# A change to a kernel

A Trainium2 kernel in raw Bass. Each change is traced through the code before it is run; then its result is given, and at the end why.

## The inputs

From the reference program:

~~~python
D_MODEL = 1024
BATCH = 1
SEQ = 256
DEPTH = 2
N_MIXERS = 3
D_FF = 2816
N_SUB = 3
EPS = 1e-6
A_HEADS = 8
A_DK = D_MODEL // A_HEADS
A_DV = D_MODEL // A_HEADS
A_CHUNK = 64
B_HEADS = 8
B_DH = D_MODEL // (2 * B_HEADS)
B_ROT = B_DH // 4
ROPE_THETA = 500000.0
Q_BLOCK = 128
C_WIDTH = 3
N_A = (DEPTH + 2) // N_MIXERS
N_B = (DEPTH + 1) // N_MIXERS
N_C = DEPTH // N_MIXERS
HEAD_DIM = 64
NSA_HEADS = 8
NSA_KV_GROUPS = 2
NSA_HPG = NSA_HEADS // NSA_KV_GROUPS
NSA_WIDTH = NSA_HEADS * HEAD_DIM
KV_WIDTH = NSA_KV_GROUPS * HEAD_DIM
CMP_BLOCK = 32
CMP_STRIDE = 16
CMP_HIDDEN = 128
SEL_BLOCK = 64
SEL_TOPK = 16
WINDOW = 512
GM_GROUPS = 8
GM_CHUNK = 128
GM_WIDTH = GM_GROUPS * HEAD_DIM
N_BRANCH = 2
ROPE_THETA_2 = 10000.0
NEG = -1e30
FORCE = 1e4
IN_SIZES = [NSA_WIDTH, 6 * KV_WIDTH, 3 * NSA_HEADS, 2 * GM_WIDTH, D_MODEL, D_MODEL]
IN_WIDTH = sum(IN_SIZES)
IN_SPLITS = np.cumsum(IN_SIZES)[:-1].tolist()
_drawn_inputs = setup_inputs
def setup_inputs(seed=0):
    out = dict(first_inputs(seed))
    for name, value in second_inputs(seed + 1).items():
        if name != "x":
            out[name + "_2"] = value
    return out
def setup_inputs(seed=0):
    import zlib
    import numpy as np
    out = dict(_drawn_inputs(seed))
    spreads = {}
    factors = {'a_onorm': 4.339,
     'b_qk_g': 5.111,
     'b_subln': 54.256,
     'cmp_pe_2': 52.242,
     'gm_ln_g_2': 61.268,
     'gm_ln_b_2': 69.567,
     'gm_bs_2': 46.308,
     'cmp_w1_2': 3.975,
     'cmp_w2_2': 3.597,
     'ffn_w_in_2': 3.253,
     'ffn_w_out_2': 3.278}
    for name, (base, spread) in spreads.items():
        noise = np.random.default_rng([zlib.crc32(name.encode()), seed]).standard_normal(out[name].shape)
        drawn = base * np.exp(spread * noise) if base else spread * noise
        out[name] = __import__('jax').numpy.asarray(drawn.astype(out[name].dtype))
    for name, factor in factors.items():
        out[name] = (out[name] * factor).astype(out[name].dtype)
    return out
~~~

## The kernel

This version passes the check below. Parts that the changes do not touch are left out, as marked.

~~~python
import math
from contextlib import ExitStack
import concourse.bass as bass
from concourse import mybir
F32 = mybir.dt.float32
F32R = mybir.dt.float32r
I32 = mybir.dt.int32
ACT = mybir.ActivationFunctionType
ALU = mybir.AluOpType
AX = mybir.AxisListType.X
P = 128
S = 256
NT = S // P
D = 1024
ND = D // P
# ... lines 16 to 19 left out
RING = 3
ADA_RING = 2
START_RING = 5
ARENA = 13312
MODS = 9 * ND
EPS = 1e-6
NEG = -1e30
NCMP = (S - 32) // 16 + 1
LAMBDA_INIT = 0.8 - 0.6 * math.exp(-0.3)
TWO_PI = 2.0 * math.pi
PI_A = 6.28125
PI_B = math.floor((TWO_PI - PI_A) * 2 ** 19) / 2 ** 19
PI_C = TWO_PI - PI_A - PI_B
C_ID = 0
# ... lines 34 to 42 stand in the diff
C_SIN = C_COS + NT * 32
C_CCOS = C_SIN + NT * 32
C_CSIN = C_CCOS + 32
C_FREQ = C_CSIN + 32
C_END = C_FREQ + 16
N_CONST = 2
# ... lines 49 to 55 stand in the diff
PIECES_C = (whole((512, 0)) + whole((1024,), 280) + whole((1816, 1304, 2328, 2840, 3352, 3864))
            + [(k0, C_IN + h * 512, 512) for h in range(2) for k0 in (0, 4)]
            + [(k0, C_OUT + h * 512, 512) for k0 in (0, 4) for h in range(2)])
class Tally:
    def __init__(self, **credits):
        self.n, self.i, self.per = dict(credits), None, {}
    def next(self, sem, by=1):
        name = label(sem)
        self.n[name] = self.n.get(name, 0) + by
        per = self.per.get(name, 0) if self.i is not None else 0
        return self.i * per + self.n[name] if per else self.n[name]
    def enter(self, i, per):
        self.i, self.per, self.before = i, {label(s): k for s, k in per}, dict(self.n)
# ... lines 69 to 76 left out
def bc(ap, shape):
    return ap.broadcast_to(shape)
def build(nc, T, out, upto=99):
    with ExitStack() as ctx:
        def sb(name, shape, dt=F32):
            return ctx.enter_context(nc.sbuf_tensor(name, shape, dt))
        def sem(name):
            return ctx.enter_context(nc.semaphore(name))
        PY = ctx.enter_context(nc.psum_tensor("PY", [P, 4, 512], F32))
        GU = ctx.enter_context(nc.psum_tensor("GU", [P, 2, 512], F32))
        TM = ctx.enter_context(nc.psum_tensor("TM", [P, 2, 512], F32))
# ... lines 88 to 94 left out
        xH = sb("xH", [P, ND, S], F32R)
        xL = sb("xL", [P, ND, S], F32R)
# ... lines 97 to 102 left out
        cst = sb("cst", [P, C_END])
        M = sb("M", [P, ARENA])
# ... lines 105 to 110 left out
        vb = sb("vb", [P, P])
# ... lines 112 to 128 left out
        modf = M[:, 0:2 * D].rearrange("p (t d s) -> p t d s", t=NT, d=ND)
        diag = M[:, 2 * D:2 * D + NT * P].rearrange("p (t s) -> p t s", t=NT)
        start_ = [M[:, ARENA - (n + 1) * PIECE:ARENA - n * PIECE] for n in range(START_RING)]
        PT = PY[:, :, :].rearrange("p (t b) (d s) -> p t (b d) s", t=NT, s=P)
        xH2 = xH[:, :, :].rearrange("p (b d) s -> p b (d s)", d=2)
# ... lines 134 to 145 stand in the diff
        vB = M[:, 6 * D:8 * D].rearrange("p (t n) -> p t n", t=NT)
        p_ = [M[:, n * D:(n + 1) * D].rearrange("p (m s) -> p m s", s=S) for n in (8, 9)]
        a_ = [M[:, (20 + n) * 512:(21 + n) * 512].rearrange("p (h s) -> p h s", s=S) for n in range(2)]
        aT = [M[:, (22 + n) * 512:(23 + n) * 512] for n in range(2)]
        rot = M[:, 24 * 512:25 * 512].rearrange("p (n t g d) -> p n t g d", n=4, t=NT, g=8)
        on_ = [M[:, n * D:(n + 1) * D] for n in range(NT)]
# ... lines 152 to 187 left out
        st8 = sb("st8", [P, 4, 32])
        GUf = GU[:, :, :].rearrange("p b n -> p (b n)")
        PAf = PY[:, 0:2, :].rearrange("p b n -> p (b n)")
        PBf = PY[:, 2:4, :].rearrange("p b n -> p (b n)")
        TMf = TM[:, :, :].rearrange("p b n -> p (b n)")
# ... lines 193 to 196 left out
        s_raw = [sem(f"s_raw{i}") for i in range(RING)]
        s_high = sem("s_high")
        s_split = sem("s_split")
        s_eaten = sem("s_eaten")
# ... lines 201 to 221 left out
        s_xl = sem("s_xl")
# ... lines 223 to 230 left out
        s_ht = sem("s_ht")
        s_hh = sem("s_hh")
        s_hl = sem("s_hl")
        s_out = sem("s_out")
        s_readA = sem("s_readA")
# ... lines 236 to 244 stand in the diff
        s_o = sem("s_o")
        s_sq = sem("s_sq")
        s_hvar = sem("s_hvar")
        s_hsd = sem("s_hsd")
# ... lines 249 to 273 left out
        s_on = sem("s_on")
        s_ot = sem("s_ot")
        ADA_FIRST = 4
        MIXER_CHUNKS = (14, 15)
# ... lines 278 to 287 left out
        def _(sp):
            t = Tally()
            def load(src, words=PIECE):
                slot = t.next("piece") % RING
                sp.wait_ge(s_split, t.next(s_split))
                for g in range(2):
                    half = slice(g * words // 2, (g + 1) * words // 2)
                    sp.dma_start(raw[:, slot, half], src[:, half]).then_inc(s_raw[slot], 16)
# ... lines 296 to 315 left out
            def load_spatial(i):
                sp.dma_start(ws_, T["gm_ws"][i].rearrange("t (g s) -> t g s", s=P)).then_inc(s_gm, 16)
                for k, name in enumerate(("gm_ln_g_2", "gm_ln_b_2")):
                    sp.dma_start(ln_[:, k, :], T[name][i].unsqueeze(0).broadcast_to([P, 512])).then_inc(s_gm, 16)
# ... lines 320 to 328 stand in the diff
                        load_compression(l - 2)
                    if l > 1 and n == 7:
# ... lines 331 to 339 stand in the diff
                if n > START_RING:
                    sp.wait_ge(s_startfree, n - START_RING)
                sp.dma_start(start_[slot], T["ada_t"][2 * c + q]).then_inc(s_start[slot], 16)
            def load_cond(k):
                sp.dma_start(cond[:, :], T["cond"][k:k + 1, :].broadcast_to([P, D])).then_inc(s_cond, 16)
            def load_ada(c, q):
                v = T["ada_t"].rearrange("(c q) p n -> q p c n", q=2)
                slot = t.next("ada") % ADA_RING
                sp.wait_ge(s_adafree, t.next(s_adafree))
                sp.dma_start(ada[:, slot, :], v[q, :, bass.ds(c, 1), :].rearrange("p c n -> p (c n)")
                             ).then_inc(s_ada[slot], 16)
            def late_constants():
                sp.dma_start(cst[:, P:C_END], T["table"][:, P:C_END]).then_inc(s_late, 16)
# ... lines 353 to 393 left out
            sp.dma_start(ident, T["table"][:, C_ID:C_ID + P]).then_inc(s_const, 16)
# ... lines 395 to 418 left out
        def _(act):
            t = Tally(done=RING)
            def cut(words=PIECE, early=0):
                slot, to = t.next("piece") % RING, t.next("weights") % RING
                act.wait_ge(s_raw[slot], t.next(s_raw[slot], 32))
                act.wait_ge(s_eaten, t.next(s_eaten) - early)
                act.activation(wH[:, to, 0:words], raw[:, slot, 0:words], ACT.Copy).then_inc(s_high, 1)
# ... lines 426 to 430 left out
            def root_table():
                act.activation(st[:, 7:8], ones[:, :], ACT.Sqrt)
# ... lines 433 to 446 left out
            def norm(l, j, before):
# ... lines 448 to 451 left out
                for i in range(NT):
# ... lines 453 to 461 left out
                    def modulate(b):
                        for d in (2 * b, 2 * b + 1):
                            ins = act.activation(modf[:, i, d, :], PT[:, i, d, :], ACT.Identity,
                                                 bias=mod[:, m + d:m + d + 1], scale=scl[:, d:d + 1])
# ... lines 466 to 484 left out
            def hidden_high():
                act.wait_ge(s_ht, t.next(s_ht))
                act.activation(hH[:, :, :].rearrange("p f s -> p (f s)"), TM[:, 0, :], ACT.Copy).then_inc(s_hh, 1)
            def silu_tile(i):
                if i == 0:
                    act.wait_ge(s_up, t.next(s_up))
                else:
                    act.wait_ge(s_eaten, t.next("done", 2))
                act.activation(sh[:, 0, i, :], GU[:, i, 0:CF], ACT.Silu).then_inc(s_silu, 1)
            def high_tile(i):
                act.wait_ge(s_ht, t.next(s_ht))
                toks = slice(i * P, (i + 1) * P)
                act.activation(hHt[:, :, :] if i else hH[:, :, toks],
                               TM[:, 0, :].rearrange("p (f s) -> p f s", f=2)[:, :, toks], ACT.Copy).then_inc(s_hh, 1)
            def ffn(l, j, before):
# ... lines 500 to 520 left out
                act.activation(gT[0:rows, :], TM[0:rows, 1, 0:P], ACT.Copy).then_inc(s_grow, 1)
# ... lines 522 to 537 left out
            def head_norm(src, dst):
                act.wait_ge(s_o, t.next(s_o))
                act.activation(dst, src, ACT.Square).then_inc(s_sq, 1)
            def head_root(n):
                act.wait_ge(s_hvar, t.next(s_hvar))
                act.activation(st8[:, 1, 0:n], st8[:, 0, 0:n], ACT.Sqrt).then_inc(s_hsd, 1)
            def evacuate(dst, src, func=ACT.Copy):
                act.wait_ge(s_eaten, t.next("done", 2))
                act.activation(dst, src, func).then_inc(s_readA, 1)
            def chained(instruction):
                instruction.then_inc(s_act, 1)
                act.wait_ge(s_act, t.next(s_act))
# ... lines 550 to 595 stand in the diff
                act.activation(xH2[:, b, :], PY[:, b, :], ACT.Copy).then_inc(s_xh, 1)
            def exponentials(u, width):
                act.wait_ge(s_max, t.next(s_max))
                for m in range(4):
                    ins = act.activation(p_[u % 2][:, m, 0:width], p_[u % 2][:, m, 0:width], ACT.Exp,
                                         bias=stu[:, u % 2, m:m + 1], accum_out=stu[:, u % 2, 4 + m:5 + m])
                ins.then_inc(s_exp, 1)
            def weights_out(u, width):
                act.wait_ge(s_at, t.next(s_at))
                act.activation(aT[u % 2][:, 0:width], TM[:, u % 2, 0:width], ACT.Copy).then_inc(s_aT, 1)
            def diff():
# ... lines 607 to 612 left out
                for c in range(4):
                    banks = GUf if c % 2 == 0 else PAf
                    act.wait_ge(s_eaten, t.next("done", 2))
                    act.activation(sq_, banks, ACT.Square).then_inc(s_sq, 1)
# ... lines 617 to 619 left out
                    act.wait_ge(s_ot, t.next(s_ot))
                    dst = (qT if c < 2 else kT)[:, 4 * (c % 2):4 * (c % 2) + 4, :].rearrange("p h s -> p (h s)")
                    act.activation(dst, TMf, ACT.Copy).then_inc(s_aT, 1)
# ... lines 623 to 641 left out
            def turned(dst, src):
                act.wait_ge(s_ot, t.next(s_ot))
                act.activation(dst, src, ACT.Copy).then_inc(s_aT, 1)
            def nsa(l):
# ... lines 646 to 649 left out
                act.wait_ge(s_ot, t.next(s_ot))
                src = TMf.rearrange("p (j g q n two) -> p j two n g q", j=2, g=2, q=16, two=2)
# ... lines 652 to 744 left out
        def _(dve):
            t = Tally(done=RING)
            def chained(instruction):
                instruction.then_inc(s_dve, 1)
                dve.wait_ge(s_dve, t.next(s_dve))
            def cut(words=PIECE):
                slot, to = t.next("piece") % RING, t.next("weights") % RING
                dve.wait_ge(s_high, t.next(s_high))
                dve.tensor_tensor(wL[:, to, 0:words], raw[:, slot, 0:words], wH[:, to, 0:words],
                                  ALU.subtract).then_inc(s_split, 1)
# ... lines 755 to 772 left out
            def ada_store(c, free, count):
                dve.wait_ge(free, count)
                at = 4 * c
# ... lines 776 to 798 left out
            def chunk(c):
                ada_products(0)
                ada_products(1)
                ada_store(c, s_adafree, t.next(s_adafree, 2))
# ... lines 803 to 855 left out
            def hidden_low():
                dve.wait_ge(s_hh, t.next(s_hh))
                dve.tensor_tensor(hL[:, :, :].rearrange("p f s -> p (f s)"), TM[:, 0, :],
                                  hH[:, :, :].rearrange("p f s -> p (f s)"), ALU.subtract).then_inc(s_hl, 1)
            def hidden_tile(i):
                dve.wait_ge(s_silu, t.next(s_silu))
                dve.tensor_tensor(sh[:, 1, i, :], sh[:, 0, i, :], GU[:, i, CF:2 * CF], ALU.mult).then_inc(s_h, 1)
            def low_tile(i):
                dve.wait_ge(s_hh, t.next(s_hh))
                toks = slice(i * P, (i + 1) * P)
                dve.tensor_tensor(hLt[:, :, :] if i else hL[:, :, toks],
                                  TM[:, 0, :].rearrange("p (f s) -> p f s", f=2)[:, :, toks],
                                  hHt[:, :, :] if i else hH[:, :, toks], ALU.subtract).then_inc(s_hl, 1)
# ... lines 869 to 911 left out
            def head_norm(src, groups, width, spread, sq):
                dve.wait_ge(s_sq, t.next(s_sq))
                chained(dve.tensor_reduce(st8[:, 2, 0:groups], sq, AX, ALU.add))
                dve.tensor_scalar(st8[:, 0, 0:groups], st8[:, 2, 0:groups], 1.0 / width, EPS,
                                  ALU.mult, ALU.add).then_inc(s_hvar, 1)
                dve.wait_ge(s_hsd, t.next(s_hsd))
                chained(dve.reciprocal(st8[:, 3, 0:groups], st8[:, 1, 0:groups]))
                chained(dve.tensor_tensor(spread, src, bc(st8[:, 3, 0:groups].unsqueeze(2), [P, groups, width]),
                                          ALU.mult))
# ... lines 921 to 954 stand in the diff
                    mask = cst[:, C_LEVEL + (n - 1) * P:C_LEVEL + n * P].bitcast(I32)
                    ins = dve.copy_predicated(att, bc(mask.unsqueeze(1), [P, 8, P]), src)
                else:
# ... lines 958 to 1014 stand in the diff
            def lambda_and_angles():
                prod = wrap[:, :, :, :].rearrange("p a t n -> p (a t n)")
                for n in range(2):
                    at = 2 * P + n * P
                    chained(dve.tensor_tensor(vb2[:, at:at + 64], vb2[:, at:at + 64], vb2[:, at + 64:at + P], ALU.mult))
                    chained(dve.tensor_reduce(lam[:, n:n + 1], vb2[:, at:at + 64], AX, ALU.add))
# ... lines 1021 to 1039 left out
            def mask_and_max(u, tile, banks):
                dve.wait_ge(s_score, t.next(s_score))
                src, dst, width = banks.rearrange("p (m s) -> p m s", s=S), p_[u % 2], P * (tile + 1)
# ... lines 1043 to 1072 left out
            def diff():
# ... lines 1074 to 1076 left out
                q4 = qk_.rearrange("p (t g n) -> p t g n", t=NT, n=64)
                shape = [P, NT, 8, 8]
                for c in range(4):
                    banks = GUf if c % 2 == 0 else PAf
# ... lines 1081 to 1114 left out
            def keys_rotated(src, branch):
                x4 = src.rearrange("p t (g n) -> p t g n", g=2)
                shape, d = [P, NT, 2, 32], kd_[:, branch]
# ... lines 1118 to 1135 left out
            def nsa(l):
# ... lines 1137 to 1174 left out
                shape = [NCMP, 2, 32]
# ... lines 1176 to 1205 left out
                at = 2 * ND + 12 * ND + (l - 2) * 8
# ... lines 1207 to 1266 left out
            def out_norm(tile):
                by_head = lambda a: a.rearrange("p (g n) -> p g n", n=P)
# ... lines 1269 to 1314 left out
        def _(pe):
# ... lines 1316 to 1372 left out
            def down_last(i):
                a = slice(i * P, (i + 1) * P)
                for h in range(2):
# ... lines 1376 to 1380 left out
                    ins.then_inc(s_eaten if i and h else s_y, 1)
# ... lines 1382 to 1385 left out
            def ffn(l, j):
# ... lines 1387 to 1397 left out
                pe.wait_ge(s_split, t.next(s_split))
# ... lines 1399 to 1401 left out
                token_tile(GU[:, 1, :], 0, slot, 1).then_inc(s_eaten, 1)
# ... lines 1403 to 1411 left out
                pe.transpose(TM[0:rows, 1, 0:P], gcol[:, 0:rows], ident).then_inc(s_gt, 1)
# ... lines 1413 to 1418 left out
                pe.wait_ge(s_split, t.next(s_split))
                token_tile(GU[:, 0, :], 1, ups, 0).then_inc(s_up, 1)
                pe.wait_ge(s_split, t.next(s_split))
# ... lines 1422 to 1425 left out
                token_tile(GU[:, 1, :], 1, ups, 1).then_inc(s_eaten, 1)
                pe.wait_ge(s_split, t.next(s_split))
# ... lines 1428 to 1431 left out
                down_tile(1, downs, False).then_inc(s_eaten, 1)
                pe.wait_ge(s_hl, t.next(s_hl))
                down_last(1)
            def token_tile(bank, q, slot, i, width=512, tiles=(0, ND - 1)):
                for k in range(4):
                    d = 4 * q + k
                    a, b = slice(i * P, (i + 1) * P), slice(k * width, (k + 1) * width)
                    ins = times_three([bank], xH[:, d, a], xL[:, d, a], [wH[:, slot, b]], [wL[:, slot, b]],
                                      d == tiles[0], d == tiles[1])
                return ins
            def by_token(banks, q, width=512, tiles=(0, ND - 1)):
                slot = t.next("piece") % RING
# ... lines 1444 to 1453 stand in the diff
                        o = banks[:, n * S:(n + 1) * S]
                        pe.matmul(o, wH[:, slot, w], xH[:, d, :], start=(d == 0 and n % 2 == 0), stop=False,
                                  skip_group_check=True)
# ... lines 1457 to 1463 stand in the diff
                slots = [t.next("piece") % RING for _ in range(2)]
                for i in range(NT):
                    for h in range(2):
                        if i == 0:
# ... lines 1468 to 1533 stand in the diff
                banks = (PAf if double and u % 2 else PBf).rearrange("p (m s) -> p m s", s=S)
                if u > double:
                    pe.wait_ge(s_scored, t.next(s_scored))
                for n, h in enumerate(heads):
                    for c in range(2):
                        r = slice(c * 64, (c + 1) * 64)
# ... lines 1540 to 1549 left out
            def diff():
                norm_and_first()
                A, B = [GU[:, i, :] for i in range(NT)], [PY[:, i, :] for i in range(NT)]
                keys = lambda h: kT[:, h, :]
                heads = lambda u: (2 * (u % 4), 2 * (u % 4) + 1)
                for c in range(1, 6):
                    if c > 1:
                        pe.wait_ge(s_readD, t.next(s_readD))
# ... lines 1558 to 1563 left out
                pe.wait_ge(s_readA, t.next(s_readA, 2))
                scores(1, 0, keys, heads(1))
                for u in range(8):
# ... lines 1567 to 1570 left out
                    if u == 4:
                        pe.wait_ge(s_readD, t.next(s_readD))
# ... lines 1573 to 1578 left out
                    if u % 4 == 3:
                        ins.then_inc(s_o, 1)
                t.next(s_scored, 2)
                pe.wait_ge(s_readD, t.next(s_readD))
                pe.wait_ge(s_on, t.next(s_on, 2))
                for d in range(ND):
                    for i in range(NT):
                        ins = pe.transpose(PYt[:, d, i * P:(i + 1) * P], on_[i][:, d * P:(d + 1) * P], ident)
                    if d % 2:
                        ins.then_inc(s_ot, 1)
                pe.wait_ge(s_xl, t.next(s_xl, 4))
# ... lines 1590 to 1608 left out
            def nsa(l):
                norm_and_first()
                A, B = [GU[:, i, :] for i in range(NT)], [PY[:, i, :] for i in range(NT)]
                def chunk(banks, width=512):
                    for q in range(2):
                        by_token([b[:, 0:width] for b in banks], q, width)
# ... lines 1615 to 1665 left out
                for i in range(NT):
                    for h in range(4):
                        for c in range(2):
                            r = slice(c * 64, (c + 1) * 64)
                            at = 64 * i + 16 * h
# ... lines 1671 to 1691 left out
                for u in range(8):
# ... lines 1693 to 1696 left out
                    for m in range(4):
                        for k in range(tile + 1):
                            dst = TMf[:, (2 * m + k) * P:(2 * m + k + 1) * P] if tile else \
# ... lines 1700 to 1702 left out
                    if 1 <= u <= 6:
                        if u % 2:
                            pe.wait_ge(s_readA, t.next(s_readA))
# ... lines 1706 to 1714 left out
                    if u % 4 == 3:
                        ins.then_inc(s_o, 1)
                pe.wait_ge(s_scored, t.next(s_scored))
                pe.wait_ge(s_readA, t.next(s_readA, 3))
                turn_tiles(PBf, lambda i, d: yo_[:, i, d * P:(d + 1) * P])
                pe.wait_ge(s_xl, t.next(s_xl, 2))
# ... lines 1721 to 1727 left out
                pe.wait_ge(s_xl, t.next(s_xl))
# ... lines 1729 to 1732 left out
                pe.wait_ge(s_xl, t.next(s_xl))
                project_last(1)
            pe.sem_inc(s_eaten, RING)
# ... lines 1736 to 1745 left out
def table():
    import numpy as np
    a = np.zeros((P, C_END), np.float32)
    p = np.arange(P)
# ... lines 1750 to 1756 stand in the diff
                                                       & (p[:, None] // m % 2 == 0) & (p[None, :] // m % 2 == 1))
    ends = np.arange(NCMP) * 16 + 31
    token = np.arange(S)
    seen = (ends[None, :] <= token[:, None]).reshape(NT, P, NCMP).transpose(1, 0, 2).reshape(P, -1)
    a[:, C_CMPM:C_CMPM + NT * NCMP] = seen
    a[:, C_CMPN:C_CMPN + NT * NCMP] = np.where(seen, 0.0, NEG)
    inv = np.float32(1.0) / (10000.0 ** (np.arange(0, 64, 2) / 64)).astype(np.float32)
    for at, f in ((C_COS, np.cos), (C_SIN, np.sin)):
        v = f((token.astype(np.float32)[:, None] * inv[None, :]).astype(np.float64))
        a[:, at:at + NT * 32] = v.reshape(NT, P, 32).transpose(1, 0, 2).reshape(P, -1)
    for at, f in ((C_CCOS, np.cos), (C_CSIN, np.sin)):
# ... lines 1768 to 1813 left out
~~~

## The check

Each version is built for the chip and then run in the instruction-level simulator with its race detector on. The run must end, and the outputs must be finite and agree with the reference within bounds. A version can fail by a data race, a semaphore race, a deadlock, NaN or inf, wrong values, a read of memory that it has not written, or a refusal by the build. The simulator fills memory that was never written with NaN and refuses most reads of bytes that still belong to an earlier tile.

## Change 1, to the kernel above

~~~diff
--- before.py
+++ after.py
@@ -34,9 +34,8 @@
 C_ZERO = C_ID + P
 C_CAUSAL = C_ZERO + P
 C_TRIL = C_CAUSAL + P
-C_SCAN = C_TRIL + P
 NLEVEL = 7
-C_LEVEL = C_SCAN + 4 * S
+C_LEVEL = C_TRIL + P
 C_CMPM = C_LEVEL + NLEVEL * P
 C_CMPN = C_CMPM + NT * NCMP
 C_COS = C_CMPN + NT * NCMP
@@ -49,7 +48,7 @@
 N_LATE = 6
 def whole(order, width=512):
     return [(k0, lo, width) for lo in order for k0 in (0, 4)]
-PIECES_A = whole((2 * D, D, 0, 2 * D + 512, 3 * D, 3 * D + 512, D + 512, 512)) + [
+PIECES_A = whole((2 * D, D, 0, D + 512, 512, 3 * D, 2 * D + 512, 3 * D + 512)) + [
     (k0, 4 * D + lo, 512) for k0 in (0, 4) for lo in (0, 512)]
 PIECES_B = whole([h * 512 for h in range(6)]) + whole([3 * D + h * 512 for h in range(2)])
 C_IN, C_OUT = 4376, 4376 + D
@@ -134,12 +133,15 @@
         xL2 = xL[:, :, :].rearrange("p (b d) s -> p b (d s)", d=2)
         ident = cst[:, C_ID:C_ID + P]
         shf = sh[:, :, :, :].rearrange("p a t f -> p (a t f)")
-        k_, q_, b_ = (M[:, n * D:(n + 1) * D] for n in range(3))
-        E = [M[:, n * D:(n + 1) * D] for n in (3, 4, 5)]
-        att = M[:, 6 * D:7 * D].rearrange("p (h s) -> p h s", s=P)
-        attX = M[:, 7 * D:7 * D + 512].rearrange("p (h s) -> p h s", s=P)
-        v_ = M[:, 7 * D + 512:9 * D + 512].rearrange("p (t n) -> p t n", t=NT)
-        g_ = M[:, 9 * D + 512:11 * D + 512].rearrange("p (t n) -> p t n", t=NT)
+        keys_ = [M[:, n * D:(n + 1) * D] for n in (0, 3)]
+        query_ = [M[:, n * D:(n + 1) * D] for n in (1, 4)]
+        total_ = query_
+        swept_ = [M[:, n * D:(n + 1) * D] for n in (2, 5)]
+        keep_ = M[:, 6 * D:7 * D]
+        att = M[:, 7 * D:8 * D].rearrange("p (h s) -> p h s", s=P)
+        attX = M[:, 8 * D:8 * D + 512].rearrange("p (h s) -> p h s", s=P)
+        v_ = M[:, 8 * D + 512:10 * D + 512].rearrange("p (t n) -> p t n", t=NT)
+        g_ = M[:, 10 * D + 512:12 * D + 512].rearrange("p (t n) -> p t n", t=NT)
         qk_, sq_ = M[:, 0:D], M[:, D:2 * D]
         qT = M[:, 2 * D:4 * D].rearrange("p (h s) -> p h s", s=S)
         kT = M[:, 4 * D:6 * D].rearrange("p (h s) -> p h s", s=S)
@@ -236,9 +238,6 @@
         s_readD = sem("s_readD")
         s_key = sem("s_key")
         s_sigq = sem("s_sigq")
-        s_ln = sem("s_ln")
-        s_expo = sem("s_expo")
-        s_decay = sem("s_decay")
         s_z = sem("s_z")
         s_gram = sem("s_gram")
         s_sel = sem("s_sel")
@@ -320,9 +319,9 @@
             def load_mixer(w, pieces, l):
                 at = 0
                 for n, (k0, lo, width) in enumerate(pieces):
-                    if l == 0 and n == 16:
-                        load_ada(MIXER_CHUNKS[0], 0)
-                        load_ada(MIXER_CHUNKS[0], 1)
+                    if l == 0 and n in (3, 6):
+                        load_ada(MIXER_CHUNKS[n // 6], 0)
+                        load_ada(MIXER_CHUNKS[n // 6], 1)
                     if n == 10:
                         gate_in(l, 1)
                     if l > 1 and n == 4:
@@ -331,9 +330,6 @@
                         load_spatial(l - 2)
                     load(w[:, at:at + 4 * width], 4 * width)
                     at += 4 * width
-                if l == 0:
-                    load_ada(MIXER_CHUNKS[1], 0)
-                    load_ada(MIXER_CHUNKS[1], 1)
             def load_start(c, q):
                 n = t.next("start")
                 slot = n % START_RING
@@ -550,46 +546,49 @@
             def high_out(dst, src):
                 act.wait_ge(s_ot, t.next(s_ot))
                 act.activation(dst, src, ACT.Copy).then_inc(s_xh, 1)
+            def key(grp):
+                act.wait_ge(s_eaten, t.next("done", 2))
+                if grp:
+                    act.wait_ge(s_z, 2)
+                act.activation(keys_[grp], PAf, ACT.Sigmoid, scale=-1.0)
+                act.activation(keep_, PAf, ACT.Sigmoid).then_inc(s_key, 1)
+            def query(grp):
+                act.wait_ge(s_eaten, t.next("done", 2))
+                act.activation(query_[grp], GUf, ACT.Silu).then_inc(s_sigq, 1)
             def hgrn():
                 norm(0, 1, "ffn")
                 cut()
                 evacuate(v_[:, :, 0:512], GU[:, :, :])
                 cut()
                 cut()
-                for grp in range(2):
-                    forget, query = (GUf, PAf) if grp else (PAf, GUf)
-                    act.wait_ge(s_eaten, t.next("done", 2))
-                    act.activation(k_, forget, ACT.Sigmoid, scale=-1.0)
-                    act.activation(E[0], forget, ACT.Abs).then_inc(s_key, 1)
-                    if grp == 0:
-                        cut()
-                    act.wait_ge(s_eaten, t.next("done", 2))
-                    act.activation(E[1], query, ACT.Sigmoid).then_inc(s_sigq, 1)
-                    if grp == 0:
-                        cut()
-                    act.wait_ge(s_key, t.next(s_key))
-                    chained(act.activation(E[0], E[0], ACT.Exp, scale=-1.0))
-                    act.activation(E[0], E[0], ACT.Ln, bias=1.0).then_inc(s_ln, 1)
-                    if grp == 0:
-                        cut()
-                        cut()
-                        evacuate(v_[:, :, 512:D], PY[:, 0:2, :])
-                    for n in range(9):
-                        if n < 8:
-                            act.wait_ge(s_expo, t.next(s_expo))
-                            e = E[(n + 1) % 3]
-                            act.activation(e, e, ACT.Exp).then_inc(s_decay, 1)
-                        if grp == 0 and n < 6 or grp == 1 and n in (6, 8):
-                            cut()
-                        if grp == 0 and n == 3:
-                            evacuate(g_[:, :, 0:512], GU[:, :, :], ACT.Silu)
-                        if grp == 0 and n == 5:
-                            evacuate(g_[:, :, 512:D], PY[:, 0:2, :], ACT.Silu)
-                    head_norm(TMf, E[0])
-                    head_root(8)
-                    high_out(xH[:, 4 * grp:4 * grp + 4, :].rearrange("p d s -> p (d s)"), GUf if grp else PBf)
-                cut()
-                cut()
+                key(0)
+                cut()
+                cut()
+                query(0)
+                cut()
+                cut()
+                key(1)
+                cut()
+                cut()
+                query(1)
+                cut()
+                cut()
+                head_norm(GUf, keys_[0])
+                evacuate(g_[:, :, 0:512], PY[:, 0:2, :], ACT.Silu)
+                cut()
+                head_root(8)
+                cut()
+                evacuate(v_[:, :, 512:D], PY[:, 0:2, :])
+                cut()
+                high_out(xH[:, 0:4, :].rearrange("p d s -> p (d s)"), GUf)
+                cut()
+                evacuate(g_[:, :, 512:D], PY[:, 0:2, :], ACT.Silu)
+                cut()
+                root_table()
+                head_norm(GUf, keys_[1])
+                head_root(8)
+                cut()
+                high_out(xH[:, 4:8, :].rearrange("p d s -> p (d s)"), TMf)
                 t.next("done", 4)
             def high_bank(b):
                 act.wait_ge(s_ot, t.next(s_ot))
@@ -921,34 +920,26 @@
             def low_out(dst, src, high):
                 dve.wait_ge(s_xh, t.next(s_xh))
                 dve.tensor_tensor(dst, src, high, ALU.subtract).then_inc(s_xl, 1)
-            def exponents(n, e):
-                if n < 8:
-                    m = 1 << (n - 1)
-                    b4, e4 = (a.rearrange("p (g two m) -> p g two m", two=2, m=m) for a in (b_, e))
-                    shape = [P, 4 * S // (2 * m), m]
-                    ref = bc(b4[:, :, 0, m - 1:m], shape)
-                    if m < 64:
-                        dve.tensor_tensor(e4[:, :, 1, :], b4[:, :, 1, :], ref, ALU.subtract)
-                    else:
-                        dve.tensor_copy(e4[:, :, 1, :], b4[:, :, 1, :])
-                    dve.tensor_tensor(e4[:, :, 0, :], ref, b4[:, :, 0, :], ALU.subtract).then_inc(s_expo, 1)
-                    return
-                b4, e4 = (a.rearrange("p (h c m) -> p h c m", h=4, c=4) for a in (b_, e))
-                chained(dve.tensor_tensor(e4[:, :, 0:2, :], bc(b4[:, :, 0:2, 63:64], [P, 4, 2, 64]), b4[:, :, 0:2, :],
-                                          ALU.subtract))
-                chained(dve.tensor_copy(e4[:, :, 2:4, :], b4[:, :, 2:4, :]))
-                dve.tensor_tensor(e4[:, :, 0, :], e4[:, :, 0, :], bc(b4[:, :, 1, 63:64], [P, 4, 64]), ALU.add)
-                dve.tensor_tensor(e4[:, :, 3, :], e4[:, :, 3, :], bc(b4[:, :, 2, 63:64], [P, 4, 64]),
-                                  ALU.add).then_inc(s_expo, 1)
-            def decayed(n, e):
+            def blocks(a, m):
+                return a.rearrange("p (g two m) -> p g two m", two=2, m=m)
+            def total(grp, n):
+                return keep_ if n == 0 else total_[grp][:, D - (D >> (n - 1)):D - (D >> n)]
+            def double(grp, n):
+                f = total(grp, n - 1).rearrange("p (g two) -> p g two", two=2)
+                chained(dve.tensor_tensor(total(grp, n), f[:, :, 0], f[:, :, 1], ALU.mult))
+            def sweep(grp, n):
                 m = 1 << (n - 1)
-                dve.wait_ge(s_decay, t.next(s_decay))
-                e4, q4, k4 = (a.rearrange("p (g two m) -> p g two m", two=2, m=m) for a in (e, q_, k_))
-                dve.tensor_tensor(e4[:, :, 1, :], e4[:, :, 1, :], q4[:, :, 1, :], ALU.mult)
-                dve.tensor_tensor(e4[:, :, 0, :], e4[:, :, 0, :], k4[:, :, 0, :], ALU.mult).then_inc(s_z, 1)
-            def select(n):
-                dve.wait_ge(s_gram, t.next(s_gram))
-                src = (PBf if n % 2 == 0 else TMf).rearrange("p (h s) -> p h s", s=P)
+                f = total(grp, n - 1).rearrange("p (g two) -> p g two", two=2)
+                q4, k4 = blocks(swept_[grp], m), blocks(keys_[grp], m)
+                shape = [P, 4 * S // (2 * m), m]
+                dve.tensor_tensor(q4[:, :, 1, :], q4[:, :, 1, :], bc(f[:, :, 0:1], shape), ALU.mult)
+                dve.tensor_tensor(k4[:, :, 0, :], k4[:, :, 0, :], bc(f[:, :, 1:2], shape), ALU.mult).then_inc(s_z, 1)
+            def first_sweep(grp):
+                dve.wait_ge(s_key, t.next(s_key))
+                dve.wait_ge(s_sigq, t.next(s_sigq))
+                dve.tensor_tensor(swept_[grp], query_[grp], keep_, ALU.mult).then_inc(s_z, 1)
+            def select(grp, n):
+                src = (TMf if (9 * grp + n) % 2 else PBf).rearrange("p (h s) -> p h s", s=P)
                 if n == 0:
                     ins = dve.tensor_tensor(att, src, bc(ident.unsqueeze(1), [P, 8, P]), ALU.mult)
                 elif n < 8:
@@ -958,57 +949,85 @@
                     ins = dve.tensor_copy(attX, src[:, 0:4, :])
                 ins.then_inc(s_sel, 1)
                 dve.wait_ge(s_sel, t.next(s_sel))
+            def level(grp, n):
+                dve.wait_ge(s_gram, t.next(s_gram))
+                if n == 1:
+                    double(grp, 1)
+                if 1 <= n < 8:
+                    sweep(grp, n)
+                if 2 <= n < 7:
+                    double(grp, n)
+                select(grp, n)
+            def by_head(a):
+                return a.rearrange("p (g n) -> p g n", n=P)
+            def square_sums(grp):
+                dve.wait_ge(s_sq, t.next(s_sq))
+                chained(dve.tensor_reduce(st8[:, 2, 0:8], by_head(keys_[grp]), AX, ALU.add))
+                dve.tensor_scalar(st8[:, 0, 0:8], st8[:, 2, 0:8], 1.0 / P, EPS, ALU.mult, ALU.add).then_inc(s_hvar, 1)
+            def normed(grp):
+                dve.wait_ge(s_hsd, t.next(s_hsd))
+                chained(dve.reciprocal(st8[:, 3, 0:8], st8[:, 1, 0:8]))
+                chained(dve.tensor_tensor(by_head(swept_[grp]), by_head(GUf), bc(st8[:, 3, 0:8].unsqueeze(2), [P, 8, P]),
+                                          ALU.mult))
+            def weighed(grp):
+                o = by_head(swept_[grp])
+                chained(dve.tensor_tensor(o, o, bc(vb[:, 0:P].unsqueeze(1), [P, 8, P]), ALU.mult))
+                o = swept_[grp].rearrange("p (t n) -> p t n", t=NT)
+                dve.tensor_tensor(o, o, g_[:, :, grp * 512:(grp + 1) * 512], ALU.mult).then_inc(s_on, 1)
             def hgrn():
                 dve.wait_ge(s_late, N_LATE * 16)
                 cut()
-                cut()
-                cut()
-                for grp in range(2):
-                    forget, query = (GUf, PAf) if grp else (PAf, GUf)
-                    dve.wait_ge(s_key, t.next(s_key))
-                    dve.tensor_scalar(b_, forget, 0.0, None, ALU.min).then_inc(s_readD, 1)
-                    if grp == 0:
-                        cut()
-                    dve.wait_ge(s_sigq, t.next(s_sigq))
-                    dve.tensor_tensor(q_, E[1], query, ALU.mult).then_inc(s_readD, 1)
-                    dve.wait_ge(s_readD, t.next(s_readD, 2))
-                    if grp == 0:
-                        cut()
-                    dve.wait_ge(s_ln, t.next(s_ln))
-                    chained(dve.tensor_tensor(E[1], b_, E[0], ALU.subtract))
-                    chained(dve.tensor_tensor_scan(b_, cst[:, C_SCAN:C_SCAN + 4 * S], E[1], 0.0, ALU.mult, ALU.add))
-                    if grp == 0:
-                        cut()
-                        cut()
-                    for n in range(9):
-                        if n < 8:
-                            exponents(n + 1, E[(n + 1) % 3])
-                        if n:
-                            decayed(n, E[n % 3])
-                            select(n - 1)
-                        if grp == 0 and n < 6 or grp == 1 and n == 7:
-                            cut()
-                    select(8)
-                    if grp == 1:
-                        cut()
-                    by_head = lambda a: a.rearrange("p (g n) -> p g n", n=P)
-                    head_norm(by_head(TMf), 8, P, by_head(q_), by_head(E[0]))
-                    chained(dve.tensor_tensor(by_head(q_), by_head(q_), bc(vb[:, 0:P].unsqueeze(1), [P, 8, P]),
-                                              ALU.mult))
-                    by_tile = q_.rearrange("p (t n) -> p t n", t=NT)
-                    dve.tensor_tensor(by_tile, by_tile, g_[:, :, grp * 512:(grp + 1) * 512], ALU.mult
-                                      ).then_inc(s_on, 1)
-                    if grp == 1:
-                        chunk(MIXER_CHUNKS[0])
-                    d = slice(4 * grp, 4 * grp + 4)
-                    low_out(xL[:, d, :].rearrange("p d s -> p (d s)"), GUf if grp else PBf,
-                            xH[:, d, :].rearrange("p d s -> p (d s)"))
+                chunk(MIXER_CHUNKS[0])
+                cut()
+                cut()
+                chunk(MIXER_CHUNKS[1])
+                cut()
+                cut()
+                first_sweep(0)
+                cut()
+                level(0, 0)
+                cut()
+                level(0, 1)
+                cut()
+                level(0, 2)
+                level(0, 3)
+                cut()
+                level(0, 4)
+                level(0, 5)
+                cut()
+                level(0, 6)
+                first_sweep(1)
+                level(0, 7)
+                cut()
+                level(0, 8)
+                dve.wait_ge(s_o, t.next(s_o))
+                level(1, 0)
+                square_sums(0)
+                level(1, 1)
+                normed(0)
+                cut()
+                level(1, 2)
+                weighed(0)
+                level(1, 3)
+                cut()
+                level(1, 4)
+                level(1, 5)
+                level(1, 6)
+                cut()
+                low_out(xL[:, 0:4, :].rearrange("p d s -> p (d s)"), GUf, xH[:, 0:4, :].rearrange("p d s -> p (d s)"))
+                level(1, 7)
+                cut()
+                level(1, 8)
+                cut()
+                square_sums(1)
+                normed(1)
+                weighed(1)
+                cut()
+                low_out(xL[:, 4:8, :].rearrange("p d s -> p (d s)"), TMf, xH[:, 4:8, :].rearrange("p d s -> p (d s)"))
+                t.next(s_o)
                 t.next(s_ot, 2)
                 t.next(s_on, 2)
                 t.next(s_readA, 4)
-                cut()
-                cut()
-                chunk(MIXER_CHUNKS[1])
             def low_bank(b):
                 dve.wait_ge(s_xh, t.next(s_xh))
                 dve.tensor_tensor(xL2[:, b, :], PY[:, b, :], xH2[:, b, :], ALU.subtract).then_inc(s_xl, 1)
@@ -1444,10 +1463,8 @@
                 pe.wait_ge(s_split, t.next(s_split))
                 token_tile(banks[0], q, slot, 0, width, tiles)
                 token_tile(banks[1], q, slot, 1, width, tiles).then_inc(s_eaten, 1)
-            def by_channel(banks, q):
-                slot = t.next("piece") % RING
-                pe.wait_ge(s_split, t.next(s_split))
-                for k in range(4):
+            def channel_part(banks, q, slot, ks):
+                for k in ks:
                     d = 4 * q + k
                     for n in range(4):
                         w = slice(k * 512 + n * P, k * 512 + (n + 1) * P)
@@ -1457,7 +1474,11 @@
                         pe.matmul(o, wH[:, slot, w], xL[:, d, :], start=False, stop=False, skip_group_check=True)
                         ins = pe.matmul(o, wL[:, slot, w], xH[:, d, :], start=False, stop=(d == ND - 1),
                                         skip_group_check=True)
-                ins.then_inc(s_eaten, 1)
+                return ins
+            def by_channel(banks, q):
+                slot = t.next("piece") % RING
+                pe.wait_ge(s_split, t.next(s_split))
+                channel_part(banks, q, slot, range(4)).then_inc(s_eaten, 1)
             def project(q, h):
                 by_token([PY[:, 2 * i + h, :] for i in range(NT)], q)
             def project_last(q):
@@ -1468,66 +1489,108 @@
                             pe.wait_ge(s_split, t.next(s_split))
                         token_tile(PY[:, 2 * i + 1, :] if q is None else PY[:, 2 * i + h, :], h if q is None else q,
                                    slots[h], i).then_inc(s_eaten if i else s_y, 1)
+            def gram(grp, n):
+                if n != 1:
+                    pe.wait_ge(s_z, t.next(s_z))
+                if grp or n > 1:
+                    pe.wait_ge(s_sel, t.next(s_sel))
+                dst, kk, qq = (a.rearrange("p (h s) -> p h s", s=P) for a in (
+                    TMf if (9 * grp + n) % 2 else PBf, keys_[grp], swept_[grp] if n else query_[grp]))
+                for h in range(8 if n < 8 else 4):
+                    if n < 8:
+                        ins = pe.matmul(dst[:, h, :], kk[:, h, :], qq[:, h, :], start=True, stop=True)
+                    else:
+                        ins = pe.matmul(dst[:, h, :], kk[:, 2 * h, :], qq[:, 2 * h + 1, :], start=True, stop=True)
+                ins.then_inc(s_gram, 1)
+            def attend(grp):
+                for h in range(4):
+                    c = slice((4 * grp + h) * P, (4 * grp + h + 1) * P)
+                    pe.matmul(GU[:, 0, h * P:(h + 1) * P], att[:, 2 * h, :], v_[:, 0, c], start=True, stop=True)
+                    pe.matmul(GU[:, 1, h * P:(h + 1) * P], att[:, 2 * h + 1, :], v_[:, 1, c], start=True, stop=False)
+                    ins = pe.matmul(GU[:, 1, h * P:(h + 1) * P], attX[:, h, :], v_[:, 0, c], start=False, stop=True)
+                ins.then_inc(s_o, 1)
+            def turn_heads(grp, dst):
+                pe.wait_ge(s_on, t.next(s_on))
+                for h in range(4):
+                    for i in range(NT):
+                        ins = pe.transpose(dst[:, h * S + i * P:h * S + (i + 1) * P],
+                                           swept_[grp][:, i * 512 + h * P:i * 512 + (h + 1) * P], ident)
+                ins.then_inc(s_ot, 1)
             def hgrn():
                 norm_and_first()
-                A, B = [GU[:, i, :] for i in range(NT)], [PY[:, i, :] for i in range(NT)]
+                B = [PY[:, i, :] for i in range(NT)]
+                def open_piece():
+                    slot = t.next("piece") % RING
+                    pe.wait_ge(s_split, t.next(s_split))
+                    return slot
                 by_channel(PAf, 0)
                 by_channel(PAf, 1)
                 pe.wait_ge(s_readA, t.next(s_readA))
                 by_channel(GUf, 0)
                 by_channel(GUf, 1)
-                pe.wait_ge(s_readD, t.next(s_readD))
-                by_token(B, 0)
-                by_token(B, 1)
-                for grp in range(2):
-                    if grp == 1:
-                        pe.wait_ge(s_readD, t.next(s_readD, 2))
-                    for n in range(9):
-                        if n:
-                            pe.wait_ge(s_z, t.next(s_z))
-                        if n > 1:
-                            pe.wait_ge(s_sel, t.next(s_sel))
-                        dst = (PBf if n % 2 == 0 else TMf).rearrange("p (h s) -> p h s", s=P)
-                        e = E[n % 3].rearrange("p (h s) -> p h s", s=P)
-                        kk, qq = (k_.rearrange("p (h s) -> p h s", s=P), q_.rearrange("p (h s) -> p h s", s=P)
-                                  ) if n == 0 else (e, e)
-                        for h in range(8 if n < 8 else 4):
-                            if n < 8:
-                                ins = pe.matmul(dst[:, h, :], kk[:, h, :], qq[:, h, :], start=True, stop=True)
-                            else:
-                                ins = pe.matmul(dst[:, h, :], kk[:, 2 * h, :], qq[:, 2 * h + 1, :],
-                                                start=True, stop=True)
-                        ins.then_inc(s_gram, 1)
-                        if grp == 0 and n < 8:
-                            if n == 0:
-                                pe.wait_ge(s_readD, t.next(s_readD))
-                            if n == 2:
-                                pe.wait_ge(s_readA, t.next(s_readA))
-                            if n == 4 or n == 6:
-                                pe.wait_ge(s_readA, t.next(s_readA))
-                            if n < 4:
-                                by_token(A if n < 2 else B, n % 2)
-                            else:
-                                by_channel(GUf if n < 6 else PAf, n % 2)
-                    pe.wait_ge(s_sel, t.next(s_sel, 2))
-                    for h in range(4):
-                        c = slice((4 * grp + h) * P, (4 * grp + h + 1) * P)
-                        pe.matmul(TM[:, 0, h * P:(h + 1) * P], att[:, 2 * h, :], v_[:, 0, c], start=True, stop=True)
-                        pe.matmul(TM[:, 1, h * P:(h + 1) * P], att[:, 2 * h + 1, :], v_[:, 1, c],
-                                  start=True, stop=False)
-                        ins = pe.matmul(TM[:, 1, h * P:(h + 1) * P], attX[:, h, :], v_[:, 0, c],
-                                        start=False, stop=True)
-                    ins.then_inc(s_o, 1)
-                    if grp == 1:
-                        pe.wait_ge(s_xl, t.next(s_xl))
-                        project(0, 0)
-                        project(0, 1)
-                    pe.wait_ge(s_on, t.next(s_on))
-                    for h in range(4):
-                        for i in range(NT):
-                            ins = pe.transpose((GUf if grp else PBf)[:, h * S + i * P:h * S + (i + 1) * P],
-                                               q_[:, i * 512 + h * P:i * 512 + (h + 1) * P], ident)
-                    ins.then_inc(s_ot, 1)
+                pe.wait_ge(s_key, t.next(s_key))
+                by_channel(PAf, 0)
+                gram(0, 0)
+                slot = open_piece()
+                channel_part(PAf, 1, slot, (0, 1))
+                gram(0, 1)
+                channel_part(PAf, 1, slot, (2, 3)).then_inc(s_eaten, 1)
+                gram(0, 2)
+                pe.wait_ge(s_sigq, t.next(s_sigq))
+                slot = open_piece()
+                channel_part(GUf, 0, slot, (0, 1))
+                gram(0, 3)
+                channel_part(GUf, 0, slot, (2, 3)).then_inc(s_eaten, 1)
+                gram(0, 4)
+                slot = open_piece()
+                channel_part(GUf, 1, slot, (0, 1))
+                gram(0, 5)
+                channel_part(GUf, 1, slot, (2, 3)).then_inc(s_eaten, 1)
+                gram(0, 6)
+                pe.wait_ge(s_key, t.next(s_key))
+                slot = open_piece()
+                token_tile(B[0], 0, slot, 0)
+                gram(0, 7)
+                token_tile(B[1], 0, slot, 1).then_inc(s_eaten, 1)
+                gram(0, 8)
+                slot = open_piece()
+                token_tile(B[0], 1, slot, 0)
+                gram(1, 0)
+                pe.wait_ge(s_sel, t.next(s_sel))
+                pe.wait_ge(s_sigq, t.next(s_sigq))
+                attend(0)
+                token_tile(B[1], 1, slot, 1).then_inc(s_eaten, 1)
+                t.next(s_sel, -1)
+                gram(1, 1)
+                pe.wait_ge(s_readA, t.next(s_readA))
+                slot = open_piece()
+                token_tile(B[0], 0, slot, 0)
+                gram(1, 2)
+                token_tile(B[1], 0, slot, 1).then_inc(s_eaten, 1)
+                gram(1, 3)
+                slot = open_piece()
+                token_tile(B[0], 1, slot, 0)
+                gram(1, 4)
+                token_tile(B[1], 1, slot, 1).then_inc(s_eaten, 1)
+                gram(1, 5)
+                turn_heads(0, GUf)
+                pe.wait_ge(s_readA, t.next(s_readA))
+                slot = open_piece()
+                token_tile(B[0], 0, slot, 0)
+                gram(1, 6)
+                token_tile(B[1], 0, slot, 1).then_inc(s_eaten, 1)
+                gram(1, 7)
+                slot = open_piece()
+                token_tile(B[0], 1, slot, 0)
+                gram(1, 8)
+                token_tile(B[1], 1, slot, 1).then_inc(s_eaten, 1)
+                pe.wait_ge(s_sel, t.next(s_sel, 2))
+                pe.wait_ge(s_xl, t.next(s_xl))
+                attend(1)
+                pe.wait_ge(s_readA, t.next(s_readA))
+                project(0, 0)
+                project(0, 1)
+                turn_heads(1, TMf)
                 pe.wait_ge(s_xl, t.next(s_xl))
                 project_last(1)
             def scores(u, tile, keys, heads, queries=qT, double=True):
@@ -1750,7 +1813,6 @@
     a[:, C_ID:C_ID + P] = np.eye(P)
     a[:, C_CAUSAL:C_CAUSAL + P] = np.where(p[None, :] <= p[:, None], 0.0, NEG)
     a[:, C_TRIL:C_TRIL + P] = p[None, :] <= p[:, None]
-    a[:, C_SCAN:C_SCAN + 4 * S] = np.arange(4 * S) % 64 != 0
     for n in range(NLEVEL):
         m = 1 << n
         a[:, C_LEVEL + n * P:C_LEVEL + (n + 1) * P] = ((p[:, None] // (2 * m) == p[None, :] // (2 * m))
~~~

### Trace

1. Hunks in order.
 - Constants: C_SCAN goes and C_LEVEL moves up. PIECES_A is reordered.
 - Arena: `keys_`, `query_` (= `total_`), `swept_`, `keep_`, and moved `att`, `attX`, `v_`, `g_`.
 - s_ln, s_expo and s_decay are removed.
 - SP: `load_ada` moves to n = 3 and n = 6.
 - ACT: `key`, `query`, and a flat `hgrn`.
 - DVE: `total`, `double`, `sweep`, `first_sweep`, `select`, `level`, and a flat `hgrn`.
 - PE: `channel_part`, `gram`, `attend`, `turn_heads`, and an interleaved `hgrn`.
 - Table: the C_SCAN fill goes.

2. Constants. C_LEVEL = C_TRIL + P follows the 128 columns of TRIL directly. The only shown readers of C_SCAN were the removed scan and the table line. Closed.

3. Arena in units of D: keys 0 and 3, query 1 and 4, swept 2 and 5, keep 6, att 7, attX 8 to 8.5, v 8.5 to 10.5, g 10.5 to 12.5. The end is 12800, below 13312. No two overlap except `total_ = query_`, which is meant. Lifetimes of the start_ slots lie partly in omitted lines.

4. Piece order. The new pairs are v low, forget 0, query 0, forget 1, query 1, g low, v high, g high, then output. PE consumes PAf, GUf, PAf, GUf, B, B, B, then `project`. ACT does key(0), query(0), key(1), query(1), g low, v high, g high. They agree. ACT and DVE each make 17 cuts in `hgrn`; against 20 pieces, three belong to omitted parts.

5. SP. At n = 3, chunk 14 goes out before piece 3, and `chunk(MIXER_CHUNKS[0])` follows the DVE cut of piece 3. At n = 6, the slots are freed by that chunk, and the second chunk follows the cuts of pieces 4 and 5. Loading piece 5 needs only older splits. No cycle appears.

6. Arithmetic. Is the sweep the right recurrence? keep = sigmoid(f), keys = sigmoid(-f), query = silu. `first_sweep` gives q times its own keep. `sweep(grp, n)` with m = 2^(n-1) multiplies the second half of q by the first half's total, and the first half of k by the second half's total. total(1) is 0:512, total(2) 512:768, and total(6) has 16 words, one per 64-token block. For n = 7, m = 64, so those 16 words make 8 pairs and blocks reach 128. Gram n must therefore use the state after sweep n-1, and gram 8 (tile 0 keys against tile 1 queries) the state after sweep 7. The formula holds.

7. `double(grp, 1)` overwrites query_[grp]. Is gram 0 still reading it? `level(grp, 1)` first waits s_gram for gram 1, issued after gram 0, and TensorE matmuls finish in program order. first_sweep's own read finished before its s_z, which gram 0 waits for. Safe.

8. key(1) overwrites `keep_`. Its readers for group 0 are first_sweep(0), double(0,1) and sweep(0,1). The guard is `act.wait_ge(s_z, 2)`, and sweep(0,1) raises s_z to 2. double(0,1) is chained before it. Safe.

9. s_z by count. DVE order is `first_sweep(0)` = 1; sweeps of level(0,1) to level(0,6) = 2, 3, 4, 5, 6, 7. Then the code has `level(0, 6)`, `first_sweep(1)`, `level(0, 7)`. So first_sweep(1) raises s_z to 8 and sweep(0,7) to 9. The eight for group 1 continue from sweep(1,1) = 10 to 16.
 PE: `if n != 1: pe.wait_ge(s_z, t.next(s_z))`. gram(0,0) waits 1; gram(0,2) 2; gram(0,3) 3; gram(0,4) 4; gram(0,5) 5; gram(0,6) 6; gram(0,7) 7, which is sweep 6, correct. gram(0,8) waits 8. That is first_sweep(1), not sweep(0,7).
 gram(1,0) then waits 9, and gram(1,2) waits 10 = sweep(1,1), so the counts line up again afterwards. Totals match, so no wait on s_z asks for a count that is never raised.

10. Does another wait order gram(0,8) behind sweep(0,7)?
 - s_sel: gram(0,2) waits 1, gram(0,3) 2, up to gram(0,8) with 7. select(0,0) gives 1 and select(0,6) gives 7, which lies in level(0,6), before first_sweep(1). No help.
 - s_split: the piece open across gram(0,7) is index 10, split by the eighth DVE cut of `hgrn` (three in omitted parts), before level(0,2). The next `open_piece` follows gram(0,8). No help.
 - s_key: its second wait precedes gram(0,7) and concerns key(1) on ACT.
 - Between the two grams stands only `token_tile(B[1], 0, slot, 1)`, whose printed body has no wait.
 So on the DVE side sweep(0,7) begins after gram(0,7), through s_gram, while PE may go through the token tile and into gram(0,8) with nothing relating the two. The Trainium skill's overview page says engines run in parallel and meet only at semaphores, and that unsynchronised access to the same memory is a hazard.

11. Are the bytes shared? sweep(0,7) writes `q4[:, :, 1, :]` of swept_[0] and `k4[:, :, 0, :]` of keys_[0]: half of each 128-token block. gram(0,8) reads `kk[:, 2 * h, :]` of keys_[0] and `qq[:, 2 * h + 1, :]` of swept_[0], each with a full 128 columns, including those halves. The overlap is real. The time the token tile takes may let the sweep finish first, which would leave the values right, but time is no ordering.

12. s_sel elsewhere. gram(1,0) waits 8 (select(0,7), same TM bank), attend(0) waits 9, `t.next(s_sel, -1)` steps back and gram(1,1) waits 9 again (PB last read by select(0,8)). The final two bring it to 18. DVE waits s_o before select(1,0) overwrites att. These close.

13. GU and PY reuse. attend(0) waits the second s_sigq, so query(1) has read GUf. turn_heads(0) waits s_on, raised after normed(0) read GUf. attend(1) waits s_xl after low_out(0) read GUf, and v high and g high are guarded by s_readA. ACT squares into keys_[0] after s_o, hence after gram(0,8) on PE. weighed(0) reads g low after s_hsd, raised by a later ACT instruction than the evacuation.

14. Ranking. The certain defect is the missing order between sweep(0,7) and gram(0,8), independent of data. s_z has one incrementing engine, so the wait count is ambiguous to no other producer; the fault is in the memory access. Wrong values follow only if PE actually gets ahead. Forecast: the race detector reports SBUF accesses to keys_[0] and swept_[0] that nothing orders.

Verdict before the run: it fails with a data race (chance of passing: 8 in 100).

### Result

The version failed with a data race.

~~~text
RaceCondition: Single-core race (core 0)
READ(M) without proper synchronization with prior op WRITE(M) which is DVE instruction #300, but this READ is only synchronized with DVE instructions through #299.
Prior Instruction I-3384 : DVE TensorTensor wait:S[s_gram]>=8 out=[dt.float32@M_set+2112:[[13312, 128], [128, 8], [1, 64]]] in=[dt.float32@M_set+2112:[[13312, 128], [128, 8], [1, 64]], dt.float32@M_set+2016:[[13312, 128], [2, 8], [0, 64]]] op=AluOpType.mult 
Current Instruction I-6872 :  PE Matmult wait:S[s_sel]>=7 out=[dt.float32@PY_set+1024:[[2048, 128], [1, 128]]] in=[dt.float32@M_set+2176:[[13312, 128], [1, 128]], dt.float32@M_set:[[13312, 128], [1, 128]]] start_tensor_calc=True stop_tensor_calc=True tile_size=(128, 128) tile_position=(0, 0) 
~~~

## Trying a fix

Steps 9–11: write #300 (I-3384) is `sweep(0, 7)`; I-6872 is `gram(0, 8)`, synchronized only through #299, `first_sweep(1)`. Swapping those DVE lines aligns the counts. Similarly, `turn_heads(0, GUf)` releases `high_out` into `xH[:, 0:4]` before piece 14's tiles read those channels; it must follow them.

~~~diff
--- before.py
+++ after.py
@@ -997,6 +997,6 @@
                 cut()
                 level(0, 6)
+                level(0, 7)
                 first_sweep(1)
-                level(0, 7)
                 cut()
                 level(0, 8)
@@ -1574,5 +1574,4 @@
                 token_tile(B[1], 1, slot, 1).then_inc(s_eaten, 1)
                 gram(1, 5)
-                turn_heads(0, GUf)
                 pe.wait_ge(s_readA, t.next(s_readA))
                 slot = open_piece()
@@ -1580,4 +1579,5 @@
                 gram(1, 6)
                 token_tile(B[1], 0, slot, 1).then_inc(s_eaten, 1)
+                turn_heads(0, GUf)
                 gram(1, 7)
                 slot = open_piece()
~~~

`s_z` is now 8 after `sweep(0, 7)` and 9 after `first_sweep(1)`, as `gram(0, 8)` and `gram(1, 0)` expect; totals stay. `s_ot` now follows piece 14's reads, so `high_out` and `low_out` overwrite no live channels. The moved transpose waits only for `weighed(0)`, before `level(1, 3)`, and `gram(1, 7)` needs nothing from `low_out`, so no cycle appears. Left-out lines and numerical agreement remain the risk. Chance of passing: 83 in 100.

The patched version passed the check.

The pass confirms that the swapped order clears the reported race. It neither times the overlap given up, `first_sweep(1)` ahead of `gram(0, 7)`'s result, nor isolates the `turn_heads` move, whose second race no run showed and whose piece numbers rest on left-out lines. "it must follow them" is too strong: a wait in `high_out` for piece 14 would also do. The patched version was not run on a chip.

## Why change 1 failed

A wait for a count proves only that so many increments have come. Here one engine makes the increments and the n-th wait asks for a count of n, so that wait may need no increment later than the n-th in the producer's order. The rule comes from the code's own counts. Before the change `s_z` had one kind of increment, from `decayed(n, ...)`, in the order of the grams.

The second rule is for `xH`: another engine's overwrite of an operand has to be ordered after its last read, by the signal that releases it or by another wait. Before the change the transposes of group 0 followed the last token and channel piece but the output ones.

The skill's overview calls unsynchronised access to the same memory a real hazard, so a chip can read unswept halves if PE gets ahead; not run.

The trace in hindsight. The forecast was right; the message shows the pair on `swept_[0]`, while the one on `keys_[0]` is read from the code. Step 9 decided it, step 10 excluded the other waits and step 11 found the shared bytes. Step 9's "The eight for group 1 continue from sweep(1,1) = 10 to 16" is loosely put: the eight are first_sweep(1) at 8 and the seven sweeps that `1 <= n < 8` gives, at 10 to 16; the conclusion is unaffected. Step 13 follows the reuse of GU and PY but not that of `xH[:, 0:4]`, which the tried patch also orders. Steps 3 and 4 lean in part on omitted lines, and both say so; step 10 uses step 4's count of three cuts in omitted parts. The result settles that the token tile between the grams supplies no order. It does not settle whether values would have come out wrong.

To carry over. When one semaphore counts two kinds of increment and the producer's order is interleaved across groups, number every increment in producer order and every wait in consumer order, then check that each wait's number is no lower than that of the last write it needs, even where the totals agree. When work is interleaved, also list the last reader of every operand that is overwritten in place.
